# A change to a kernel

A Trainium2 kernel in raw Bass. Each change is traced through the code before it is run; then its result is given, and at the end why.

## The inputs

From the reference program:

~~~python
D_MODEL = 1024
BATCH = 1
SEQ = 2048
DEPTH = 1
CTX_LEN = 256
GRID_W = 64
D_INNER = 2 * D_MODEL
W_POOL = D_INNER // 2
W_SSD = D_INNER - W_POOL
POOL_WINDOWS = (2, 4, 8, 16)
N_POOL_GROUPS = len(POOL_WINDOWS)
POOL_GROUP_W = W_POOL // N_POOL_GROUPS
SSD_HEADDIM = 64
SSD_HEADS = W_SSD // SSD_HEADDIM
SSD_GROUPS = 4
SSD_HEADS_PER_GROUP = SSD_HEADS // SSD_GROUPS
D_STATE = 128
D_CONV = 4
CONV_LEFT = D_CONV // 2
CHUNK = 128
N_DIR = 2
GN = SSD_GROUPS * D_STATE
CONV_DIM = W_SSD + 2 * GN
OFF_POOL_Z = W_POOL
OFF_SSD_Z = 2 * W_POOL
OFF_XBC = 2 * W_POOL + W_SSD
OFF_DT = OFF_XBC + CONV_DIM
PROJ_DIM = OFF_DT + N_DIR * SSD_HEADS
EPS = 1e-6
_first_inputs = first_inputs
_narrow_inputs = first_inputs
CHUNK_2 = 64
D_MIX = D_MODEL
D_LRU = D_MIX // 2
D_ATTN = D_MIX - D_LRU
HEAD_DIM = 64
N_ATTN_HEADS = D_ATTN // HEAD_DIM
LRU_BLOCKS = 8
LRU_BLOCK_W = D_LRU // LRU_BLOCKS
CONV_W = 4
LRU_C = 8.0
Q_BLOCK = 128
N_IN = 2 * D_LRU + 4 * D_ATTN + N_ATTN_HEADS
def setup_inputs(seed=0):
    out = dict(first_inputs(seed))
    for name, value in second_inputs(seed + 1).items():
        if name != "x":
            out[name + "_2"] = value
    return out
def setup_inputs(seed=0):
    import zlib
    import numpy as np
    out = dict(_drawn_inputs(seed))
    spreads = {}
    factors = {'conv_b': 8.0, 'd_skip': 8.0, 'ssd_norm_w': 2.71, 'b_gate_a_2': 3.339}
    for name, (base, spread) in spreads.items():
        noise = np.random.default_rng([zlib.crc32(name.encode()), seed]).standard_normal(out[name].shape)
        drawn = base * np.exp(spread * noise) if base else spread * noise
        out[name] = __import__('jax').numpy.asarray(drawn.astype(out[name].dtype))
    for name, factor in factors.items():
        out[name] = (out[name] * factor).astype(out[name].dtype)
    return out
~~~

## The kernel

This version passes the check below. Parts that the changes do not touch are left out, as marked.

~~~python
from contextlib import ExitStack, contextmanager
import numpy as np
import concourse.bass as bass
from concourse import mybir
ALU = mybir.AluOpType
ACT = mybir.ActivationFunctionType
AX_X = mybir.AxisListType.X
F32 = mybir.dt.float32
F32R = mybir.dt.float32r
P = 128
D = 1024
KT = D // P
SEQ, CTX = 2048, 256
TOK = SEQ + CTX
LT, CT = SEQ // P, CTX // P
TT = LT + CT
CH = 512
NCH = SEQ // CH
EPS = 1e-6
W_HALF = 1024
HEADS, GROUPS, HPG, HD, NS = 16, 4, 4, 64, 128
NDH = 2 * HEADS
WINDOWS = (2, 4, 8, 16)
GRID_R, GRID_C = 32, 64
# ... lines 25 to 35 left out
        self.sem, self.base, self.local = sem, 0, 0
# ... lines 37 to 45 left out
        before = self.base + self.local
# ... lines 47 to 52 left out
class Kit:
    def __init__(self, nc):
        self.nc, self.in_use = nc, []
    def sbuf(self, ctx, name, shape, dt=F32):
        return ctx.enter_context(self.nc.sbuf_tensor(name, shape, dt))
    def psum(self, ctx, name, shape):
        return ctx.enter_context(self.nc.psum_tensor(name, shape, F32))
    def sem(self, name):
        self.in_use.append(self.nc.alloc_semaphore(name))
        return self.in_use[-1]
# ... lines 63 to 72 left out
        sb = lambda *args: kit.sbuf(ctx, *args)
# ... lines 74 to 322 left out
        self.turned, self.stored, self.func, self.scale, self.width = turned, stored, func, scale, width
# ... lines 324 to 327 left out
    def num(self, back=0):
        b = self.b0 - back
        return b if self.i is None else b + 2 * self.i
    def at(self, table, d=0):
        first = table[self.b0 + d]
        if self.i is None:
            return first
        rate = table[self.b0 + d + 2] - first
        for k in range(self.turns):
            assert table[self.b0 + d + 2 * k] == first + rate * k, (self.b0, d, k)
        return first + rate * self.i
RAW_W = 2 + SEQ + 3 + CTX + 1
CTX_AT = SEQ + 3
def project(nc, kit, a, s, name, kinds, plan, xT, w_dram, conv, has_ctx):
# ... lines 342 to 359 left out
    with ExitStack() as ctx:
        sb = lambda *args: kit.sbuf(ctx, *args)
# ... lines 362 to 389 left out
        def walk(eng, body, per=None):
# ... lines 391 to 403 left out
        with nc.Block() as block:
# ... lines 405 to 434 left out
                def body(w):
                    load_w(w, 2)
                    if kind_of[w.b0].how == "pool" and (w.b0 - kind_of[w.b0].first) % 2 == 0:
                        wait(sp, pool_ok, w.at(T_pool))
                        grp = (w.num() - kind_of[w.b0].first)
                        g0 = (w.b0 - kind_of[w.b0].first) // 2
                        g = g0 if w.i is None else g0 + w.i
                        if g0 == 0:
                            wait(sp, tok_out, 16 * T_tok[w.b0])
                        sp.dma_start(inv, a["inv_count"][g:g + 1, :].partition_broadcast(P) if isinstance(g, int)
                                     else a["inv_count"][bass.ds(g, 1), :].partition_broadcast(P)).then_inc(inv_in, 16)
                    if w.b0 >= 1:
                        stores(Where(w.b0 - 1, w.i, w.turns))
# ... lines 448 to 456 left out
            def _(act):
# ... lines 458 to 470 left out
                def body(w):
# ... lines 472 to 475 left out
                    for c in range(kd.chunks):
                        act.wait_ge(ch_ok, w.at(T_ch) + c + 1)
                        cols, width = chunk_cols(c)
# ... lines 479 to 495 left out
                        if kd.how == "conv":
                            at = conv.left + c * CH if c < NCH else conv.left + CTX_AT
# ... lines 498 to 500 left out
                        else:
                            at = c * CH if c < NCH else CTX_AT
                            act.activation(direct[n][:, at:at + width], src, kd.func,
                                           scale=kd.scale).then_inc(ev_ok, 1)
# ... lines 505 to 511 left out
            def _(v):
# ... lines 513 to 528 left out
                def step(ins):
                    dve.mark(ins)
                    v.wait_ge(dve.sem, dve.value)
                def conv_block(w):
# ... lines 533 to 535 left out
                    bias = conv.tab[:, bass.ds(conv.b_at + m, 1)] if w.i is not None \
# ... lines 537 to 547 left out
                def pool_block(w):
# ... lines 549 to 567 left out
                    rows = spans(box, u, GRID_R, lambda x, i, j: x[:, i:j, :])
# ... lines 569 to 573 left out
                def body(w):
                    kd = kind_of[w.b0]
                    low(w, 1)
                    if w.b0 >= 1:
                        read_groups(Where(w.b0 - 1, w.i, w.turns))
                    if kd.how == "conv":
                        conv_block(w)
                    if kd.how == "pool":
                        pool_block(w)
# ... lines 583 to 600 left out
            def _(pe):
                def turn(w, groups):
                    kd, n = kind_of[w.b0], w.b0 % 2
                    src = act_b if kd.how == "conv" else direct[n]
                    for g in groups:
                        if g == groups[0]:
                            if kd.how == "conv":
                                pe.wait_ge(silu_ok, w.at(T_conv, 1))
                            else:
                                pe.wait_ge(ev_ok, w.at(T_ch, 1))
                        wait(pe, te_ok, w.at(T_gr) + max(0, g - 2))
# ... lines 612 to 614 left out
                def body(w):
# ... lines 616 to 618 left out
                    for c in range(kd.chunks):
                        cols, width = chunk_cols(c)
                        if before is not None:
                            pe.wait_ge(ev_ok, w.at(T_ch, -1) + min(c, before.chunks - 1) + 1)
# ... lines 623 to 656 left out
def softplus(v, step, exp, out, x, t):
# ... lines 658 to 666 left out
    step(v.scalar_tensor_tensor(t[2], t[2], 1.0, t[0], ALU.add, ALU.mult))
    step(v.tensor_scalar(t[0], x, 0.0, None, ALU.max))
    step(v.scalar_tensor_tensor(out, t[2], 2.0, t[0], ALU.mult, ALU.add))
def ssd_decays(nc, kit, a, s, r):
    F = TT * NDH
    with ExitStack() as ctx:
        sb = lambda *args: kit.sbuf(ctx, *args)
        bias, alog = sb("dt_bias_row", [P, NDH]), sb("a_log_row", [P, NDH])
        xr, adt, tot = sb("dt_raw", [P, TT, NDH]), sb("adt", [P, TT, NDH]), sb("acum_end", [P, TT, NDH])
# ... lines 676 to 681 stand in the diff
        psE = kit.psum(ctx, "psE", [P, 2, 512])
        k = kit
# ... lines 684 to 690 stand in the diff
            def _(sp):
                for dst, src in ((bias[:], a["dt_bias"].partition_broadcast(P)), (alog[:], a["a_log"].partition_broadcast(P)),
                                 (xr[:], a["dt_tok"].rearrange("(t p) c -> p t c", p=P)),
                                 (sel[0][:], a["sel_last"]), (sel[1][:], a["sel_first"]),
# ... lines 695 to 705 stand in the diff
                act.activation(alog[:], alog[:], ACT.Exp).then_inc(e_done, 1)
                act.wait_ge(ek_ok, 1)
                act.activation(t[0][:], t[0][:], ACT.Exp).then_inc(e_done, 1)
                act.wait_ge(ac_ok, 4)
                act.activation(r.eac[:], r.acum[:], ACT.Exp).then_inc(e_done, 1)
                act.wait_ge(ek_ok, 2)
                act.activation(r.wst[:], t[0][:], ACT.Exp).then_inc(e_done, 1)
                act.activation(r.cdec[:], tot[:], ACT.Exp).then_inc(e_done, 1)
            @block.vector
            def _(v):
                def step(ins):
                    dve.mark(ins)
                    v.wait_ge(dve.sem, dve.value)
# ... lines 719 to 721 left out
                v.wait_ge(ld, 128)
# ... lines 723 to 735 left out
                v.tensor_tensor_scan(sums[:, 0, :], keepm[0][:], rows[:, 0, :], 0.0, ALU.mult, ALU.add).then_inc(scan_ok, 1)
                v.tensor_tensor_scan(sums[:, 1, ::-1], keepm[1][:, ::-1], rows[:, 1, ::-1], 0.0, ALU.mult,
                                     ALU.add).then_inc(scan_ok, 1)
                for d in range(2):
                    v.wait_ge(back_ok, d + 1)
                    v.tensor_copy(r.acum[:, :, d * HEADS:(d + 1) * HEADS],
                                  psB[:, d, 0:TT * HEADS].rearrange("p (t h) -> p t h", h=HEADS)).then_inc(ac_ok, 1)
                for d in range(2):
# ... lines 744 to 749 stand in the diff
                v.wait_ge(e_done, 4)
                v.tensor_tensor(r.wst[:], r.wst[:], r.dt[:], ALU.mult)
            @block.tensor
            def _(pe):
                pe.wait_ge(adt_ok, 1)
                for d in range(2):
                    for g in range(5):
                        q = 5 * d + g
# ... lines 758 to 762 left out
                for d in range(2):
                    pe.wait_ge(scan_ok, d + 1)
# ... lines 765 to 768 left out
                for d in range(2):
                    pe.wait_ge(ac_ok, d + 1)
                    pe.matmul(psE[:, d, 0:TT * HEADS].rearrange("p (t h) -> p t h", h=HEADS), sel[d][:],
                              r.acum[:, :, d * HEADS:(d + 1) * HEADS], start=True, stop=True).then_inc(end_ok, 1)
def heads_of(row):
    return row.unsqueeze(2).to_broadcast([P, HEADS, HD])
def by_head(t):
    return t.rearrange("p (h d) -> p h d", d=HD)
def ssd_states(nc, kit, a, s, r):
    STEPS = 19
    with ExitStack() as ctx:
        sb = lambda *args: kit.sbuf(ctx, *args)
        xs = [sb(f"st_xs{n}", [P, W_HALF]) for n in range(2)]
        bt = [sb(f"st_b{n}", [P, GROUPS * NS]) for n in range(2)]
        xw = [sb(f"st_xw{n}", [P, W_HALF]) for n in range(2)]
        mid = sb("st_mid", [P, W_HALF])
        psS = [kit.psum(ctx, f"psS{n}", [P, W_HALF]) for n in range(2)]
        k = kit
        ld = [k.sem(f"st_loaded{n}") for n in range(2)]
        zero_ok, xw_ok, s_ok, h_ok = (k.sem(f"st_{n}") for n in ("zeroed", "weighted", "summed", "state_ready"))
# ... lines 789 to 797 left out
        def walk(eng, body, count=0, tally=None):
# ... lines 799 to 810 left out
        with nc.Block() as block:
            @block.sync
            def _(sp):
                def load(j, n):
                    c = chunk(j)
                    if not isinstance(j, int) or j >= 2:
                        sp.wait_ge(s_ok, j - 1)
                    sp.dma_start(xs[n][:], tok(a["xs_tok"], c)).then_inc(ld[n], 16)
                    sp.dma_start(bt[n][:], tok(a["b_tok"], c)).then_inc(ld[n], 16)
# ... lines 820 to 827 left out
            def _(g):
                def body(j, half, n):
                    d = 0 if isinstance(j, int) and j >= 17 else 1
                    c = chunk(j)
                    weight = heads_of(one(r.wst, c)[:, d * HEADS:(d + 1) * HEADS])
                    g.wait_ge(ld[n], 32 * (half + 1))
                    if not isinstance(j, int) or j >= 2:
                        g.wait_ge(s_ok, j - 1)
                    g.tensor_tensor(by_head(xw[n][:]), by_head(xs[n][:]), weight, ALU.mult).then_inc(xw_ok, 1)
                walk(g, body)
            @block.tensor
            def _(pe):
                def body(j, half, n):
                    pe.wait_ge(xw_ok, j + 1)
                    if not isinstance(j, int) or j >= 2:
                        pe.wait_ge(h_ok, j - 1)
                    for grp in range(GROUPS):
                        mm = pe.matmul(psS[n][:, grp * 256:(grp + 1) * 256], bt[n][:, grp * NS:(grp + 1) * NS],
                                       xw[n][:, grp * 256:(grp + 1) * 256], start=True, stop=True)
                    mm.then_inc(s_ok, 1)
                walk(pe, body)
            @block.vector
            def _(v):
                v.memset(r.hb[:, 17, :], 0.0).then_inc(zero_ok, 1)
                v.memset(r.hf[0][:], 0.0).then_inc(zero_ok, 1)
                v.wait_ge(zero_ok, 2)
                def body(j, half, n):
                    c = chunk(j)
                    if isinstance(j, int) and j >= 17:
                        src, dst, d = r.hf[j - 17][:], r.hf[18 - j][:], 0
                    else:
                        src, dst, d = r.hb[:, c, :], r.hb[:, c - 1, :], 1
                    decay = heads_of(one(r.cdec, c)[:, d * HEADS:(d + 1) * HEADS])
                    v.wait_ge(s_ok, j + 1)
                    dve.mark(v.tensor_tensor(by_head(mid[:]), by_head(src), decay, ALU.mult))
                    v.wait_ge(dve.sem, dve.value)
                    v.tensor_tensor(dst, mid[:], psS[n][:], ALU.add).then_inc(h_ok, 1)
                    v.wait_ge(h_ok, j + 1)
                walk(v, body, 1, dve)
def ssd_outputs(nc, kit, a, s, r):
# ... lines 868 to 892 stand in the diff
            return t[c * P:(c + 1) * P, :] if isinstance(c, int) else t[bass.ds(c * P, P), :]
        def cols(t, c):
            t = t.rearrange("g n l -> n g l")
            return t[:, :, c * P:(c + 1) * P] if isinstance(c, int) else t[:, :, bass.ds(c * P, P)]
        def part(t, c, d):
            return t[:, c, d * HEADS:(d + 1) * HEADS]
# ... lines 899 to 1013 stand in the diff
                    pe.wait_ge(S["xw_ok"], c + 1)
                    if not first:
# ... lines 1016 to 1029 stand in the diff
                        pe.wait_ge(S["g_ok"], c)
                    offset(n, r.hf[n]).then_inc(S["off_f_ok"], 1)
                    pe.wait_ge(S["m_ok"], 2 * c + 2)
                    pe.wait_ge(S["xd_ok"], 3 * c + 3)
                    for q in range(2):
# ... lines 1035 to 1048 stand in the diff
                    early(2 * i + 2, i + 1, 0)
# ... lines 1050 to 1056 stand in the diff
        r = Names()
        r.dt, r.acum, r.eac, r.wst, r.cdec = (sb("ssd_" + n, [P, TT, NDH]) for n in ("dt", "acum", "eac", "wst", "cdec"))
        r.dskip = sb("ssd_dskip", [P, HEADS])
        ssd_decays(nc, kit, a, s, r)
        r.hb = sb("ssd_hb", [P, LT + 2, W_HALF])
        r.hf = [sb(f"ssd_hf{n}", [P, W_HALF]) for n in range(2)]
        ssd_states(nc, kit, a, s, r)
        ssd_outputs(nc, kit, a, s, r)
def walk_tiles(eng, body, tally=None, per=0):
# ... lines 1066 to 1084 left out
def mix_out(nc, kit, a, s):
    MT = 2 * KT
    with ExitStack() as ctx:
        sb = lambda *args: kit.sbuf(ctx, *args)
# ... lines 1089 to 1106 left out
        S = k.sems("m_", ("rows_in", "scaled", "w_hi_ok", "w_lo_ok", "ssq", "root4", "gs", "yp", "hi_p", "hi_g", "lo_p", "lo_g",
                  "pool", "turn_g", "turn_h", "half", "r", "sq", "root", "x1", "mv", "root2", "hn", "ev_a", "ev_v",
                  "d_in", "zp_in", "g_in", "x_in", "x1_out", "h2_out", "sum_ok"))
        p_in = [k.sem(f"m_piece_loaded{n}") for n in range(4)]
        dve = Tally(k.sem("m_dve_chain"))
        with nc.Block() as block:
            @block.sync
            def _(sp):
# ... lines 1115 to 1122 left out
                def load(t):
# ... lines 1124 to 1131 left out
                    sp.dma_start(g[:], rows_at(a["g_tok"], t)).then_inc(S["g_in"], 16)
# ... lines 1133 to 1135 left out
                def body(t, n):
                    if not ends(t) and not (isinstance(t, int) and t == LT - 2):
                        load(t + 2)
                    sp.wait_ge(S["x1"], t + 1)
                    if not ends(t):
                        sp.dma_start(xt[:], rows_at(a["x"], t + 1)).then_inc(S["x_in"], 16)
                    sp.dma_start(rows_at(a["x1"], t), rt[:]).then_inc(S["x1_out"], 16)
# ... lines 1143 to 1158 left out
            def _(act):
                for q in range(MT):
                    v_at = V_PSCALE + q if q < KT else V_SNORM + q - KT
                    act.wait_ge(S["scaled"], q + 1)
                    act.activation(w_hi[:, q, :], piece[q % 4][:], ACT.Copy,
                                   scale=s.cols1[:, v_at:v_at + 1]).then_inc(S["w_hi_ok"], 1)
                def squares(t):
# ... lines 1166 to 1173 left out
                    act.activation(st4[:, 1, :], st4[:, 0, :], ACT.Sqrt, scale=1.0 / 256,
                                   bias=s.eps[:, 0:1]).then_inc(S["root4"], 1)
# ... lines 1176 to 1182 left out
                def evacuate(t):
# ... lines 1184 to 1186 left out
                    for q in range(KT // 2):
                        ins = act.activation(tiles(h2t)[:, q, :], psH[:, q, :], ACT.Identity,
                                             scale=s.mod2[:, 1, q:q + 1], bias=s.mod2[:, 0, q:q + 1])
                    ins.then_inc(S["ev_a"], 1)
                def body(t, n):
                    if not ends(t):
                        squares(t + 1)
                        highs(t + 1, 1 - n)
                    if not starts(t):
                        evacuate(t - 1)
                    act.wait_ge(S["r"], 2 * (t + 1))
                    for q in range(2):
                        ins = act.activation(hn[:, q * CH:(q + 1) * CH], rt[:, q * CH:(q + 1) * CH], ACT.Square,
                                             accum_out=st1[:, q:q + 1])
                        ins.then_inc(S["sq"], 1)
                    act.wait_ge(S["sum_ok"], t + 1)
                    act.activation(st1[:, 3:4], st1[:, 2:3], ACT.Sqrt, scale=1.0 / D, bias=s.eps[:, 0:1]).then_inc(S["root"], 1)
                    act.wait_ge(S["mv"], t + 1)
                    act.activation(st1[:, 5:6], mv[:, 1:2], ACT.Sqrt, bias=s.eps[:, 1:2]).then_inc(S["root2"], 1)
# ... lines 1206 to 1211 left out
                def step(ins):
                    dve.mark(ins)
                    v.wait_ge(dve.sem, dve.value)
# ... lines 1215 to 1289 left out
            def _(pe):
                def front(t, n):
# ... lines 1292 to 1323 left out
                def body(t, n):
                    half(t, n, 0)
                    if not ends(t):
                        front(t + 1, 1 - n)
                    if not starts(t):
                        turned_norm(t - 1)
                    half(t, n, 1)
# ... lines 1331 to 1335 left out
def split_h2(nc, kit, a, hT):
    hi, lo = hT
    with ExitStack() as ctx:
        h = [kit.sbuf(ctx, f"h2_raw{n}", [P, SEQ]) for n in range(2)]
        ld = [kit.sem(f"h2_loaded{n}") for n in range(2)]
# ... lines 1341 to 1373 left out
def lru(nc, kit, a, s):
    NT = W2 // P
    with ExitStack() as ctx:
        sb = lambda *args: kit.sbuf(ctx, *args)
        xc, rr, ii, rt, zr = (sb(f"l_{n}", [P, NT, SEQ]) for n in ("xc", "gate_a", "gate_x", "root", "zr"))
        inv = [sb(f"l_inv{n}", [P, SEQ]) for n in range(2)]
        dec = [sb(f"l_decay{n}", [P, SEQ]) for n in range(2)]
# ... lines 1381 to 1383 left out
        ones = sb("l_ones", [P, 2])
# ... lines 1385 to 1388 left out
        S = k.sems("l_", ("w_zero", "w_in", "gate", "sig", "ask", "exp", "halfc", "tanh", "root", "ix", "u", "h",
                          "sq", "hz", "out", "sum", "rms"))
        x_in, z_in = [k.sem(f"l_x_loaded{n}") for n in range(NT)], k.sem("l_z_loaded")
# ... lines 1392 to 1455 left out
                def step(ins):
                    dve.mark(ins)
                    v.wait_ge(dve.sem, dve.value)
# ... lines 1459 to 1483 left out
        sb = lambda *args: kit.sbuf(ctx, *args)
# ... lines 1485 to 1487 left out
        rows, one, sums = sb("f_rows", [NH2, SEQ]), sb("f_ones", [NH2, SEQ]), sb("f_sums", [NH2, SEQ])
        whole = sb("f_scaled", [NH2, SEQ])
        parts = [sb(f"f_part{n}", [NH2, SEQ], F32R) for n in range(2)]
        S = kit.sems("f_", ("fl_in", "ask", "exp", "soft", "soft_out", "rows_in", "sums", "out"))
# ... lines 1492 to 1511 left out
                def step(ins):
                    dve.mark(ins)
                    v.wait_ge(dve.sem, dve.value)
# ... lines 1515 to 1525 left out
                v.tensor_copy(parts[0][:], whole[:]).then_inc(S["sums"], 1)
                v.wait_ge(S["sums"], 1)
                v.tensor_tensor(parts[1][:], whole[:], parts[0][:].bitcast(F32), ALU.subtract).then_inc(S["sums"], 1)
def attention(nc, kit, a, s, y):
    VD, QT = HD2 + 1, SEQ // P
# ... lines 1531 to 1539 left out
    with ExitStack() as ctx:
        sb = lambda *args: kit.sbuf(ctx, *args)
        rk, rq = sb("t_k_raw", [P, SEQ]), sb("t_q_raw", [P, SEQ])
        KA, QA = ([sb(f"t_{m}{n}", [P, SEQ], F32R) for n in range(2)] for m in ("KA", "QA"))
        KB, QB = ([sb(f"t_{m}{n}", [KB_ROWS, SEQ], F32R) for n in range(2)] for m in ("KB", "QB"))
# ... lines 1545 to 1548 left out
        causal, full = sb("t_causal", [P, 2, P]), sb("t_full", [P, P])
        ident_r, mask_q, mask_k = sb("t_ident", [P, P], F32R), sb("t_mask_q", [P, P], F32R), sb("t_mask_k", [P, 2 * P], F32R)
# ... lines 1551 to 1553 left out
        psS = [kit.psum(ctx, f"t_psS{n}", [P, 2, CH]) for n in range(2)]
        psO = kit.psum(ctx, "t_psO", [VD, CH])
        psX = kit.psum(ctx, "t_psX", [P, CH])
        turned_y = psX[:, 0:4 * VD].rearrange("p (t d) -> p t d", d=VD)
        S = kit.sems("t_", ("tables_in", "ready", "raw_in", "act_split", "dve_split", "first", "first_read", "max",
                            "x_turned", "x_read", "logits", "prob", "pv", "out_read", "spare"))
        row_in = [kit.sem(f"t_rows_loaded{n}") for n in range(2)]
# ... lines 1561 to 1569 left out
        with nc.Block() as block:
# ... lines 1571 to 1589 left out
                def rows(h, n):
                    g.dma_start(KM[n][HD2:HD2 + 2, :], a["forget"][h]).then_inc(row_in[n], 16)
                    g.dma_start(KB[n][HD2:HD2 + 2, :], a["forget"][h]).then_inc(row_in[n], 16)
                    g.dma_start(va[n][:, :, 0:HD2], heads_v[h]).then_inc(row_in[n], 16)
# ... lines 1594 to 1716 left out
            def _(v):
                def step(ins):
                    dve.mark(ins)
                    v.wait_ge(dve.sem, dve.value)
                def split(h, n, k):
                    cols = slice(k % 2 * (SEQ // 2), (k % 2 + 1) * (SEQ // 2))
# ... lines 1723 to 1787 left out
                v.tensor_copy(mask_k[:, 0:P], full[:]).then_inc(S["ready"], 1)
# ... lines 1789 to 1800 left out
def out2(nc, kit, a, s, y):
    NT = W2 // P
    with ExitStack() as ctx:
        sb = lambda *args: kit.sbuf(ctx, *args)
        w_hi, w_lo = sb("o_w_hi", [P, 2 * NT, D], F32R), sb("o_w_lo", [P, 2 * NT, D], F32R)
        gate, gain, bias = (sb(f"o_{n}", [P, D]) for n in ("gate", "gain", "bias"))
# ... lines 1807 to 1816 left out
        bn, mv, st = sb("o_bn", [P, 2, 6]), sb("o_mv", [P, 2]), sb("o_st", [P, 2])
        psA, psR = (kit.psum(ctx, f"o_ps{n}", [P, 2, CH]) for n in "AR")
        psG = [kit.psum(ctx, f"o_psG{n}", [P, NT, P]) for n in range(2)]
        S = kit.sems("o_", ("rows_in", "scaled", "w_hi", "w_lo", "za_in", "za", "sq", "root", "ya", "turn", "hi_r",
                            "hi_a", "lo_r", "lo_a", "prod", "res", "mv", "root2", "norm", "y"))
# ... lines 1822 to 1824 left out
        half = LT // 2
        def walk(eng, body, tally=None, per=0):
# ... lines 1827 to 1838 left out
        def late(t):
            return not isinstance(t, int) or t >= 2
        with nc.Block() as block:
# ... lines 1842 to 1855 left out
                def body(t, i, n):
                    sp.wait_ge(S["y"], t + 1)
                    sp.dma_start(rows_at(a["out"], t), x[n][:]).then_inc(out[n], 16)
                    if not isinstance(t, int) or t < LT - 2:
                        sp.wait_ge(out[n], 16 * (i + 1))
                        load(t + 2, n)
# ... lines 1862 to 1867 left out
                def body(t, i, n):
                    g.wait_ge(S["norm"], t + 1)
                    g.tensor_tensor(x[n][:], x[n][:], bias[:], ALU.add).then_inc(S["y"], 1)
# ... lines 1871 to 1873 left out
            def _(act):
                for q in range(2 * NT):
                    v_at = V2_NLRU + q
                    act.wait_ge(S["scaled"], q + 1)
                    act.activation(w_hi[:, q, :], piece[q % 2][:], ACT.Copy,
                                   scale=s.cols2[:, v_at:v_at + 1]).then_inc(S["w_hi"], 1)
# ... lines 1880 to 1894 left out
                def body(t, i, n):
                    if not ends(t):
                        highs(t + 1, i + n, 1 - n)
                    act.wait_ge(S["mv"], t + 1)
                    act.activation(st[:, 0:1], mv[:, 1:2], ACT.Sqrt, bias=s.eps[:, 1:2]).then_inc(S["root2"], 1)
# ... lines 1900 to 1903 left out
                def step(ins):
                    dve.mark(ins)
                    v.wait_ge(dve.sem, dve.value)
# ... lines 1907 to 1968 left out
                def body(t, i, n):
                    if not ends(t):
                        turn(t + 1, 1 - n)
                    pe.wait_ge(S["lo_r"], t + 1)
                    pe.wait_ge(S["lo_a"], t + 1)
                    if not starts(t):
                        pe.wait_ge(S["res"], t)
                    for m, acc in enumerate((psR, psA)):
                        for h in range(2):
                            for q in range(m * NT, (m + 1) * NT):
                                for j, (yy, w) in enumerate(((yh, w_hi), (yh, w_lo), (yl, w_hi))):
                                    mm = pe.matmul(acc[:, h, :], yy[n][:, q, :], w[:, q, h * CH:(h + 1) * CH],
                                                   start=(q == m * NT and j == 0), stop=(q == (m + 1) * NT - 1 and j == 2))
                        mm.then_inc(S["prod"], 1)
# ... lines 1983 to 1985 left out
def packed(inputs):
    i = {k: np.asarray(v) for k, v in inputs.items()}
    tiles = lambda v: np.ascontiguousarray(v.reshape(-1, P).T)
    def rows(w):
        return w.reshape(-1, P, w.shape[1]).transpose(1, 0, 2)
# ... lines 1991 to 2010 left out
    upper = (r[:, None] <= r[None, :]).astype(f)
    return {
        "x": i["x"][0], "ctx": i["ctx"][0], "cols1": cols1, "cols2": cols2, "ident": np.eye(P, dtype=f),
        "c3": np.ascontiguousarray(c3.reshape(KT, P, 3).transpose(1, 0, 2)),
        "wada": blocks(wada, 256), "gate_bias": np.concatenate([i["b_ada"][0, 2 * D:], i["b_ada_2"][0, 2 * D:]]).reshape(8, 256),
        "w_in": blocks(w_in, P), "w_in_2": blocks(w_in_2, P), "inv_count": inv,
        "sel_last": np.outer(r == P - 1, np.ones(P)).astype(f), "sel_first": np.outer(r == 0, np.ones(P)).astype(f),
        "keep_fwd": np.tile((np.arange(TOK) % P != 0).astype(f), (HEADS, 1)),
# ... lines 2019 to 2024 stand in the diff
        "pool_w": np.ascontiguousarray(i["pool_w"][0].reshape(4, 2, P, 256).transpose(2, 0, 1, 3)),
        "w_out": np.ascontiguousarray(rows(i["w_out"][0])), "final_norm": i["final_norm_w"].reshape(1, D),
        "b_fgate": np.repeat(i["b_fgate_2"][0], P // NH2).reshape(P, 1),
        "w_gate_a": i["w_gate_a_2"][0], "w_gate_x": i["w_gate_x_2"][0],
        "w_out_2": np.ascontiguousarray(rows(i["w_out_2"][0])),
        "ln_gain": i["ln_gain_2"][0].reshape(1, D), "ln_bias": i["ln_bias_2"][0].reshape(1, D),
    }
# ... lines 2032 to 2038 stand in the diff
def tables(nc, kit, a, s):
    ok = kit.sem("tables_loaded")
    with nc.Block() as block:
        @block.sync
        def _(sp):
            for dst, src in ((s.cols1, a["cols1"]), (s.cols2, a["cols2"]), (s.ident, a["ident"])):
                sp.dma_start(dst[:], src).then_inc(ok, 16)
            sp.wait_ge(ok, 48)
# ... lines 2047 to 2051 left out
    kit, s = Kit(nc), Names()
    with ExitStack() as keep:
        s.cols1, s.cols2 = kit.sbuf(keep, "cols1", [P, P]), kit.sbuf(keep, "cols2", [P, 64])
        s.ident = kit.sbuf(keep, "ident", [P, P])
# ... lines 2056 to 2087 left out
~~~

## The check

Each version is built for the chip and then run in the instruction-level simulator with its race detector on. The run must end, and the outputs must be finite and agree with the reference within bounds. A version can fail by a data race, a semaphore race, a deadlock, NaN or inf, wrong values, a read of memory that it has not written, or a refusal by the build. The simulator fills memory that was never written with NaN and refuses most reads of bytes that still belong to an earlier tile.

## Change 1, to the kernel above

~~~diff
--- before.py
+++ after.py
@@ -676,6 +676,7 @@
         t = [sb(f"sp_tmp{n}", [P, TT, NDH]) for n in range(3)]
         sel = [sb(f"sel_{n}", [P, P]) for n in ("last", "first")]
         rows, sums = sb("adt_rows", [HEADS, 2, TOK]), sb("acum_rows_sb", [HEADS, 2, TOK])
+        parts = [sb(f"acum_part{n}", [HEADS, 2, TOK], F32R) for n in range(2)]
         keepm = [sb(f"chunk_keep{n}", [HEADS, TOK]) for n in range(2)]
         psA = [kit.psum(ctx, f"psA{n}", [HEADS, 4, P]) for n in range(2)]
         psB = kit.psum(ctx, "psB", [P, 2, 512])
@@ -684,7 +685,7 @@
         ld, ek_ok, e_done = k.sem("d_loaded"), k.sem("d_exp_asked"), k.sem("d_exp_done")
         adt_ok, tr_ok, rd_ok = k.sem("d_adt_ready"), k.sem("d_rows_turned"), k.sem("d_rows_read")
         scan_ok, back_ok, ac_ok, end_ok = (k.sem(n) for n in ("d_scanned", "d_sums_turned", "d_acum_ready", "d_ends_ready"))
-        st = k.sem("d_rows_stored")
+        st, part_ok = k.sem("d_rows_stored"), k.sem("d_part_ready")
         dve = Tally(k.sem("d_dve_chain"))
         with nc.Block() as block:
             @block.sync
@@ -695,11 +696,12 @@
                                  (keepm[0][:], a["keep_fwd"]), (keepm[1][:], a["keep_bwd"]),
                                  (r.dskip[:], a["d_skip"].partition_broadcast(P))):
                     sp.dma_start(dst, src).then_inc(ld, 16)
-                sp.wait_ge(scan_ok, 2)
-                for d in range(2):
-                    sp.dma_start(a["acum_rows"][:, d * HEADS:(d + 1) * HEADS, :].rearrange("t h l -> h t l"),
-                                 sums[:, d].rearrange("h (t l) -> h t l", l=P)).then_inc(st, 16)
-                sp.wait_ge(st, 32)
+                for m in range(2):
+                    sp.wait_ge(part_ok, m + 1)
+                    for d in range(2):
+                        sp.dma_start(a["acum_rows"][m, :, d * HEADS:(d + 1) * HEADS, :].rearrange("t h l -> h t l"),
+                                     parts[m][:, d].rearrange("h (t l) -> h t l", l=P).bitcast(F32)).then_inc(st, 16)
+                sp.wait_ge(st, 64)
             @block.scalar
             def _(act):
                 act.wait_ge(ld, 128)
@@ -744,6 +746,10 @@
                     v.wait_ge(end_ok, d + 1)
                     v.tensor_copy(tot[:, :, d * HEADS:(d + 1) * HEADS],
                                   psE[:, d, 0:TT * HEADS].rearrange("p (t h) -> p t h", h=HEADS)).then_inc(ac_ok, 1)
+                v.wait_ge(scan_ok, 2)
+                v.tensor_copy(parts[0][:], sums[:]).then_inc(part_ok, 1)
+                v.wait_ge(part_ok, 1)
+                v.tensor_tensor(parts[1][:], sums[:], parts[0][:].bitcast(F32), ALU.subtract).then_inc(part_ok, 1)
                 v.wait_ge(ac_ok, 4)
                 step(v.tensor_tensor(t[0][:], tot[:], r.acum[:], ALU.subtract))
                 v.nop().then_inc(ek_ok, 1)
@@ -868,25 +874,27 @@
     with ExitStack() as ctx:
         sb = lambda *args: kit.sbuf(ctx, *args)
         two = lambda name, shape: [sb(f"{name}{n}", shape) for n in range(2)]
-        rowb, xs, bt, zt = two("y_decay", [P, NDH, P]), two("y_xs", [P, W_HALF]), two("y_b", [P, 512]), two("y_z", [P, W_HALF])
+        dec, xs, bt, zt = two("y_decay", [P, NDH, P]), two("y_xs", [P, W_HALF]), two("y_b", [P, 512]), sb("y_z", [P, W_HALF])
+        seg_r, seg_l = sb("y_seg_r", [10, NDH * P], F32R), sb("y_seg_l", [10, 8, P], F32R)
         bT, cT = two("y_bT", [P, GROUPS, P]), two("y_cT", [P, GROUPS, P])
         xd = two("y_xd", [P, 2, W_HALF])
-        xw, xk = two("y_xw", [P, W_HALF]), sb("y_xskip", [P, W_HALF])
-        cbm = two("y_cb", [P, 2, GROUPS, P])
-        y, t2 = two("y_out", [P, W_HALF]), sb("y_t2", [P, W_HALF])
-        mid = sb("y_mid", [P, W_HALF])
-        tri = sb("y_masks", [P, 2, P])
+        xw, xk = sb("y_xw", [P, W_HALF]), sb("y_xskip", [P, W_HALF])
+        cb = two("y_cb", [P, GROUPS, P])
+        y, tmp = sb("y_out", [P, W_HALF]), sb("y_tmp", [P, W_HALF])
+        tri, tri_r = sb("y_masks", [P, 2, P]), sb("y_masks_r", [P, 2, P], F32R)
+        ident_r = sb("y_ident", [P, P], F32R)
         psCB = kit.psum(ctx, "psCB", [P, GROUPS, P])
+        psE = kit.psum(ctx, "psSeg", [P, 4, P])
         psS = kit.psum(ctx, "psSt", [P, W_HALF])
         psY = kit.psum(ctx, "psY", [P, W_HALF])
         psO = kit.psum(ctx, "psO", [P, W_HALF])
         k = kit
-        names = ("xw_ok", "xd_ok", "cb_ok", "cbm_ok", "s_ok", "h_ok", "segf_ok", "expf_ok", "expb_ok", "m_ok",
-                 "off_f_ok", "off_b_ok", "t1_ok", "t2_ok", "yd_ok", "g_ok", "relu_ok")
+        names = ("xw_ok", "xd_ok", "cb_ok", "cbm_ok", "s_ok", "h_ok", "seg_ok", "exp_ok", "m_ok", "ready",
+                 "off_f_ok", "off_b_ok", "t1_ok", "t2_ok", "yd_ok", "g_ok")
         S = k.sems("y_", names)
         ld = [k.sem(f"y_loaded{n}") for n in range(2)]
-        st = [k.sem(f"y_stored{n}") for n in range(2)]
-        mk_in = k.sem("y_masks_loaded")
+        st, z_in = k.sem("y_stored"), k.sem("y_z_loaded")
+        mk_in, const_in, row_in = k.sem("y_masks_loaded"), k.sem("y_seg_constants_loaded"), k.sem("y_seg_rows_loaded")
         dve = Tally(k.sem("y_dve_chain"))
         NC = LT
         def tokens(t, c):
@@ -899,115 +907,134 @@
         with nc.Block() as block:
             @block.sync
             def _(sp):
-                sp.dma_start(tri[:, 0], a["upper"]).then_inc(mk_in, 16)
-                sp.dma_start(tri[:, 1], a["lower"]).then_inc(mk_in, 16)
+                sp.dma_start(tri[:, 0], a["causal_turned"]).then_inc(mk_in, 16)
+                sp.dma_start(tri[:, 1], a["causal"]).then_inc(mk_in, 16)
                 def load(c, n):
-                    row = a["acum_rows"][c:c + 1] if isinstance(c, int) else a["acum_rows"][bass.ds(c, 1)]
-                    sp.dma_start(rowb[n][:].rearrange("p h l -> p (h l)"),
-                                 row.rearrange("o h l -> o (h l)").partition_broadcast(P)).then_inc(ld[n], 16)
                     for dst, src in ((xs[n][:], tokens(a["xs_tok"], c)), (bt[n][:], tokens(a["b_tok"], c)),
-                                     (zt[n][:], tokens(a["z_tok"], c)), (bT[n][:], cols(a["bT"], c)), (cT[n][:], cols(a["cT"], c))):
+                                     (bT[n][:], cols(a["bT"], c)), (cT[n][:], cols(a["cT"], c))):
                         sp.dma_start(dst, src).then_inc(ld[n], 16)
-                def store(c, n):
+                def store(c, n, last=False):
                     sp.wait_ge(S["g_ok"], c + 1)
-                    sp.dma_start(tokens(a["g_tok"], c), y[n][:]).then_inc(st[n], 16)
+                    sp.dma_start(tokens(a["g_tok"], c), y[:]).then_inc(st, 16)
+                    if not last:
+                        sp.dma_start(zt[:], tokens(a["z_tok"], c + 1)).then_inc(z_in, 16)
                 load(0, 0)
+                sp.dma_start(zt[:], tokens(a["z_tok"], 0)).then_inc(z_in, 16)
                 load(1, 1)
                 with sp.Fori(0, NC // 2 - 1) as i:
                     for n in range(2):
                         store(2 * i + n, n)
                         load(2 * i + n + 2, n)
                 for n in range(2):
-                    store(NC - 2 + n, n)
-                for n in range(2):
-                    sp.wait_ge(st[n], 16 * NC // 2)
+                    store(NC - 2 + n, n, n == 1)
+                sp.wait_ge(st, 16 * NC)
             @block.gpsimd
             def _(g):
-                with g.Fori(0, NC // 2) as i:
+                def rows(c):
+                    at = (lambda m: a["acum_rows"][m, c]) if isinstance(c, int) else \
+                        (lambda m: a["acum_rows"][m, bass.ds(c, 1)].rearrange("o h l -> (o h) l"))
+                    for m in range(2):
+                        g.dma_start(seg_r[m:m + 1, :].rearrange("o (h l) -> o h l", l=P),
+                                    at(m).rearrange("(o h) l -> o h l", o=1)).then_inc(row_in, 16)
+                        g.dma_start(seg_l[2 + 4 * m:6 + 4 * m], at(m).rearrange("(q j) l -> j q l", j=4)).then_inc(row_in, 16)
+                def body(c, half, n, last):
+                    g.wait_ge(ld[n], 80 * (half + 1))
+                    if not isinstance(c, int) or c > 0:
+                        g.wait_ge(S["s_ok"], c)
+                    g.tensor_tensor(by_head(xw[:]), by_head(xs[n][:]), heads_of(part(r.wst, c, 0)),
+                                    ALU.mult).then_inc(S["xw_ok"], 1)
+                    for d in range(2):
+                        g.tensor_tensor(by_head(xd[n][:, d, :]), by_head(xs[n][:]), heads_of(part(r.dt, c, d)),
+                                        ALU.mult).then_inc(S["xd_ok"], 1)
+                    if not isinstance(c, int) or c > 0:
+                        g.wait_ge(S["t1_ok"], c)
+                    g.tensor_tensor(by_head(xk[:]), by_head(xs[n][:]), heads_of(r.dskip[:]),
+                                    ALU.mult).then_inc(S["xd_ok"], 1)
+                    if isinstance(c, int) and c == 0:
+                        g.wait_ge(S["seg_ok"], 8)
+                    if not last:
+                        rows(c + 1)
+                g.dma_start(seg_r[:], a["seg_r"]).then_inc(const_in, 16)
+                g.dma_start(seg_l[:], a["seg_l"]).then_inc(const_in, 16)
+                g.wait_ge(const_in, 32)
+                rows(0)
+                for n in range(2):
+                    body(n, 0, n, False)
+                with g.Fori(1, NC // 2 - 1) as i:
                     for n in range(2):
-                        c = 2 * i + n
-                        g.wait_ge(ld[n], 96 * (i + 1))
-                        g.tensor_tensor(by_head(xw[n][:]), by_head(xs[n][:]), heads_of(part(r.wst, c, 0)),
-                                        ALU.mult).then_inc(S["xw_ok"], 1)
-                        for d in range(2):
-                            g.tensor_tensor(by_head(xd[n][:, d, :]), by_head(xs[n][:]), heads_of(part(r.dt, c, d)),
-                                            ALU.mult).then_inc(S["xd_ok"], 1)
-                        g.wait_ge(S["t1_ok"], c)
-                        g.tensor_tensor(by_head(xk[:]), by_head(xs[n][:]), heads_of(r.dskip[:]),
-                                        ALU.mult).then_inc(S["xd_ok"], 1)
+                        body(2 * i + n, i, n, False)
+                for n in range(2):
+                    body(NC - 2 + n, NC // 2 - 1, n, n == 1)
             @block.scalar
             def _(act):
-                with act.Fori(0, NC // 2) as i:
+                def body(c, half, n):
+                    for q in range(8):
+                        act.wait_ge(S["seg_ok"], 8 * c + q + 1)
+                        if q == 0 and (not isinstance(c, int) or c > 1):
+                            act.wait_ge(S["yd_ok"], c - 1)
+                        act.activation(dec[n][:, 4 * q:4 * q + 4, :], psE[:], ACT.Exp).then_inc(S["exp_ok"], 1)
+                for n in range(2):
+                    body(n, 0, n)
+                with act.Fori(1, NC // 2) as i:
                     for n in range(2):
-                        c = 2 * i + n
-                        act.wait_ge(ld[n], 96 * (i + 1))
-                        for h in range(HEADS, NDH):
-                            ins = act.activation(rowb[n][:, h, :], rowb[n][:, h, :], ACT.Relu, scale=-1.0,
-                                                 bias=r.acum[:, c, h:h + 1])
-                        ins.then_inc(S["relu_ok"], 1)
-                        act.wait_ge(S["relu_ok"], c + 1)
-                        act.activation(rowb[n][:, HEADS:NDH, :], rowb[n][:, HEADS:NDH, :], ACT.Exp,
-                                       scale=-1.0).then_inc(S["expb_ok"], 1)
-                        act.wait_ge(S["segf_ok"], c + 1)
-                        act.activation(rowb[n][:, 0:HEADS, :], rowb[n][:, 0:HEADS, :], ACT.Exp).then_inc(S["expf_ok"], 1)
+                        body(2 * i + n, i, n)
             @block.vector
             def _(v):
                 def step(ins):
                     dve.mark(ins)
                     v.wait_ge(dve.sem, dve.value)
                 def front(c, half, n):
-                    v.wait_ge(ld[n], 96 * (half + 1))
-                    for h in range(HEADS):
-                        ins = v.tensor_scalar(rowb[n][:, h, :], rowb[n][:, h, :], r.acum[:, c, h:h + 1], 0.0,
-                                              ALU.subtract, ALU.min)
-                    ins.then_inc(S["segf_ok"], 1)
                     v.wait_ge(S["cb_ok"], c + 1)
-                    for d in range(2):
-                        ins = v.tensor_tensor(cbm[n][:, d], psCB[:], tri[:, d].unsqueeze(1).to_broadcast([P, GROUPS, P]),
-                                              ALU.mult)
-                        ins.then_inc(S["cbm_ok"], 1)
+                    v.tensor_copy(cb[n][:], psCB[:]).then_inc(S["cbm_ok"], 1)
                     if not isinstance(c, int) or c > 0:
                         v.wait_ge(S["h_ok"], c)
-                    step(v.tensor_tensor(by_head(mid[:]), by_head(r.hf[n][:]), heads_of(part(r.cdec, c, 0)), ALU.mult))
+                    step(v.tensor_tensor(by_head(tmp[:]), by_head(r.hf[n][:]), heads_of(part(r.cdec, c, 0)), ALU.mult))
                     v.wait_ge(S["s_ok"], c + 1)
                     if not isinstance(c, int) or c > 0:
                         v.wait_ge(S["off_f_ok"], c)
-                    v.tensor_tensor(r.hf[1 - n][:], mid[:], psS[:], ALU.add).then_inc(S["h_ok"], 1)
-                    for d, e in enumerate((S["expf_ok"], S["expb_ok"])):
-                        v.wait_ge(e, c + 1)
-                        v.wait_ge(S["cbm_ok"], 2 * c + d + 1)
-                        m = rowb[n][:, d * HEADS:(d + 1) * HEADS, :].rearrange("p (g q) l -> p g q l", g=GROUPS)
-                        v.tensor_tensor(m, m, cbm[n][:, d].unsqueeze(2).to_broadcast([P, GROUPS, HPG, P]),
+                    v.tensor_tensor(r.hf[1 - n][:], tmp[:], psS[:], ALU.add).then_inc(S["h_ok"], 1)
+                def products(c, n):
+                    v.wait_ge(S["cbm_ok"], c + 1)
+                    for d in range(2):
+                        v.wait_ge(S["exp_ok"], 8 * c + 4 * d + 4)
+                        m = dec[n][:, d * HEADS:(d + 1) * HEADS, :].rearrange("p (g q) l -> p g q l", g=GROUPS)
+                        v.tensor_tensor(m, m, cb[n][:].unsqueeze(2).to_broadcast([P, GROUPS, HPG, P]),
                                         ALU.mult).then_inc(S["m_ok"], 1)
                 def back(c, half, n):
                     v.wait_ge(S["off_f_ok"], c + 1)
-                    if not isinstance(half, int) or half > 0:
-                        v.wait_ge(st[n], 16 * half)
-                    step(v.tensor_tensor(by_head(y[n][:]), by_head(psO[:]), heads_of(part(r.eac, c, 0)), ALU.mult))
+                    if not isinstance(c, int) or c > 0:
+                        v.wait_ge(st, 16 * c)
+                    step(v.tensor_tensor(by_head(y[:]), by_head(psO[:]), heads_of(part(r.eac, c, 0)), ALU.mult))
                     v.wait_ge(S["yd_ok"], c + 1)
-                    v.tensor_tensor(y[n][:], y[n][:], psY[:], ALU.add).then_inc(S["t1_ok"], 1)
+                    v.tensor_tensor(y[:], y[:], psY[:], ALU.add).then_inc(S["t1_ok"], 1)
                     v.wait_ge(S["off_b_ok"], c + 1)
-                    step(v.tensor_tensor(by_head(t2[:]), by_head(psO[:]), heads_of(part(r.eac, c, 1)), ALU.mult))
-                    step(v.tensor_tensor(y[n][:], y[n][:], t2[:], ALU.add))
-                    v.tensor_tensor(y[n][:], y[n][:], zt[n][:], ALU.mult).then_inc(S["g_ok"], 1)
+                    v.wait_ge(S["h_ok"], c + 1)
+                    step(v.tensor_tensor(by_head(tmp[:]), by_head(psO[:]), heads_of(part(r.eac, c, 1)), ALU.mult))
+                    step(v.tensor_tensor(y[:], y[:], tmp[:], ALU.add))
+                    v.wait_ge(z_in, 16 * (c + 1))
+                    v.tensor_tensor(y[:], y[:], zt[:], ALU.mult).then_inc(S["g_ok"], 1)
                 v.wait_ge(mk_in, 32)
+                v.tensor_copy(tri_r[:], tri[:]).then_inc(S["ready"], 1)
+                v.tensor_copy(ident_r[:], s.ident[:]).then_inc(S["ready"], 1)
                 front(0, 0, 0)
+                products(0, 0)
                 front(1, 0, 1)
                 back(0, 0, 0)
+                products(1, 1)
                 with v.Fori(1, NC // 2) as i:
                     with dve.turn(i - 1, 8, NC // 2 - 1):
-                        front(2 * i, i, 0)
-                        back(2 * i - 1, i - 1, 1)
-                        front(2 * i + 1, i, 1)
-                        back(2 * i, i, 0)
+                        for n in range(2):
+                            front(2 * i + n, i, n)
+                            back(2 * i + n - 1, i, 1 - n)
+                            products(2 * i + n, n)
                 back(NC - 1, NC // 2 - 1, 1)
             @block.tensor
             def _(pe):
                 def early(c, half, n):
-                    pe.wait_ge(ld[n], 96 * (half + 1))
+                    pe.wait_ge(ld[n], 80 * (half + 1))
                     first = isinstance(c, int) and c == 0
                     if not first:
-                        pe.wait_ge(S["cbm_ok"], 2 * c)
+                        pe.wait_ge(S["cbm_ok"], c)
                     for g in range(GROUPS):
                         mm = pe.matmul(psCB[:, g, :], bT[n][:, g, :], cT[n][:, g, :], start=True, stop=True)
                     mm.then_inc(S["cb_ok"], 1)
@@ -1016,14 +1043,23 @@
                         pe.wait_ge(S["h_ok"], c)
                     for g in range(GROUPS):
                         mm = pe.matmul(psS[:, g * 256:(g + 1) * 256], bt[n][:, g * NS:(g + 1) * NS],
-                                       xw[n][:, g * 256:(g + 1) * 256], start=True, stop=True)
+                                       xw[:, g * 256:(g + 1) * 256], start=True, stop=True)
                     mm.then_inc(S["s_ok"], 1)
                 def offset(c, state):
                     for g in range(GROUPS):
                         mm = pe.matmul(psO[:, g * 256:(g + 1) * 256], cT[c][:, g, :], state[:, g * 256:(g + 1) * 256],
                                        start=True, stop=True)
                     return mm
-                def late(c, n):
+                def exponents(c, q):
+                    if q == 0:
+                        pe.wait_ge(row_in, 64 * (c + 1))
+                    if not isinstance(c, int) or c > 0 or q > 0:
+                        pe.wait_ge(S["exp_ok"], 8 * c + q)
+                    out = psE[:].rearrange("p h l -> p (h l)")
+                    pe.matmul(out, seg_l[:, q, :], seg_r[:, q * CH:(q + 1) * CH], start=True, stop=False)
+                    pe.matmul(psE[:], ident_r[:], tri_r[:, q // 4].unsqueeze(1).to_broadcast([P, 4, P]), start=False,
+                              stop=True).then_inc(S["seg_ok"], 1)
+                def late(c, n, last=False):
                     first = isinstance(c, int) and c == 0
                     if not first:
                         pe.wait_ge(S["h_ok"], c)
@@ -1035,14 +1071,19 @@
                         pe.matmul(psY[:, q * CH:(q + 1) * CH], s.ident[:], xk[:, q * CH:(q + 1) * CH],
                                   start=True, stop=False, skip_group_check=True)
                         for h in range(8 * q, 8 * q + 8):
+                            if not last and h % 2 == 0:
+                                exponents(c + 1, h // 2)
                             for d in range(2):
-                                mm = pe.matmul(psY[:, h * HD:(h + 1) * HD], rowb[n][:, d * HEADS + h, :],
+                                mm = pe.matmul(psY[:, h * HD:(h + 1) * HD], dec[n][:, d * HEADS + h, :],
                                                xd[n][:, d, h * HD:(h + 1) * HD], start=False,
                                                stop=(h == 8 * q + 7 and d == 1), skip_group_check=True)
                     mm.then_inc(S["yd_ok"], 1)
                     pe.wait_ge(S["t1_ok"], c + 1)
                     offset(n, r.hb[:, c, :]).then_inc(S["off_b_ok"], 1)
+                pe.wait_ge(S["ready"], 2)
                 early(0, 0, 0)
+                for q in range(8):
+                    exponents(0, q)
                 with pe.Fori(0, NC // 2 - 1) as i:
                     early(2 * i + 1, i, 1)
                     late(2 * i, 0)
@@ -1050,7 +1091,7 @@
                     late(2 * i + 1, 1)
                 early(NC - 1, NC // 2 - 1, 1)
                 late(NC - 2, 0)
-                late(NC - 1, 1)
+                late(NC - 1, 1, True)
 def ssd(nc, kit, a, s):
     with ExitStack() as ctx:
         sb = lambda *args: kit.sbuf(ctx, *args)
@@ -2019,6 +2060,9 @@
         "keep_bwd": np.tile((np.arange(TOK) % P != P - 1).astype(f), (HEADS, 1)),
         "upper": upper, "lower": np.ascontiguousarray(upper.T),
         "causal": ((upper.T - 1) * 1e30).astype(f),
+        "seg_r": np.concatenate([np.zeros((2, NDH * P)),
+                                 np.tile(-1.0 * (np.arange(NDH * P) // P % 4 == np.arange(4)[:, None]), (2, 1))]).astype(f),
+        "seg_l": np.ones((10, 8, P), f),
         "causal_turned": np.ascontiguousarray(((upper - 1) * 1e30).astype(f)),
         "dt_bias": i["dt_bias"][0].reshape(1, NDH), "a_log": i["a_log"][0].reshape(1, NDH),
         "d_skip": i["d_skip"][0].reshape(1, HEADS),
@@ -2032,7 +2076,7 @@
 SCRATCH = {"gate_rows": [P, 2 * D],
            "xs_tok": [TOK, W_HALF], "b_tok": [TOK, GROUPS * NS], "z_tok": [SEQ, W_HALF], "dt_tok": [TOK, NDH],
            "bT": [4, P, SEQ], "cT": [4, P, SEQ], "zpT": [8, P, SEQ], "dT": [8, P, SEQ],
-           "acum_rows": [TT, NDH, P], "g_tok": [SEQ, W_HALF],
+           "acum_rows": [2, TT, NDH, P], "g_tok": [SEQ, W_HALF],
            "x1": [SEQ, D], "h2T": [KT, P, SEQ],
            "xcT": [4, P, SEQ], "zrT": [4, P, SEQ], "qkT": [8, P, SEQ], "va_tok": [SEQ, 2 * W2], "flT": [1, NH2, SEQ],
            "softf": [P, P], "forget": [NH2, 2, SEQ], "hzT": [4, P, SEQ]}
~~~

### Trace

1. The hunks in order.
- `ssd_decays`: adds `parts` (two F32R tiles `[16, 2, 2304]`) and semaphore `part_ok`.
- SP of `ssd_decays`: stores both parts to `acum_rows[m, ...]`, four DMAs, final wait `st` 64.
- DVE of `ssd_decays`: a rounding copy and a subtraction.
- `ssd_outputs` allocation: `rowb` becomes `dec`; new `seg_r`, `seg_l`, `tri_r`, `ident_r`, `psE` (PSUM); `zt`, `xw`, `y` become single; `cbm` becomes `cb`; `mid` and `t2` merge into `tmp`; semaphores `seg_ok`, `exp_ok`, `ready`, `z_in`, `const_in`, `row_in`, a single `st`.
- SP: `load` loses `rowb` and `zt`; z is loaded in `store`.
- Pool: row loads, a peeled loop, waits on `ld[n]` of 80.
- ACT: eight exponentials per chunk from `psE`.
- DVE: `front`, `products`, `back`.
- PE: `early` waits for 80; new `exponents`, interleaved in `late`.
- `packed` adds `seg_r` and `seg_l`; `acum_rows` gains a leading 2.

2. Decay parts. `v.tensor_copy(parts[0][:], sums[:])` follows `v.wait_ge(scan_ok, 2)`, so both scans are complete. The subtraction follows `v.wait_ge(part_ok, 1)`. SP waits for `part_ok` 1, then 2, before the stores, which view the parts as F32 on both sides, so no cast is asked of SP. Four stores give 64, the final wait. Closed.

3. PSUM in `ssd_outputs`: `psCB` 1 bank, `psE` 1, `psS`, `psY` and `psO` 2 each. That is 8 of 8, and `psE` shares its bank with nothing. Fits.

4. SBUF is near the limit, so bytes per partition are added. New set: `dec` 32768, `xs` 8192, `bt` 4096, `zt` 4096, `seg_r` 16384, `seg_l` 4096, `bT` 4096, `cT` 4096, `xd` 16384, `xw` 4096, `xk` 4096, `cb` 4096, `y` 4096, `tmp` 4096, `tri` 1024, `tri_r` 1024, `ident_r` 512. Sum 117248. Held by `ssd`: 5 x 2304 + 64 + 18 x 4096 + 8192 = 93504. The printed `cols1`, `cols2` and `ident` take 1280. Total 212032 of about 208 KiB (about 212,800), leaving about 800. The old set was 115712, so growth is 1536. The small persistent tiles (`eps`, `mod2` and the like) are in lines left out. It fits on the printed lines, with a residual risk.

5. Are the new operands legal? `seg_r` and `seg_l` are F32R, filled from F32 DRAM tensors by `g.dma_start`. The Trainium skill's DMA page says a float32r destination always casts and that casts belong to GpSimd's queue, which is the queue used. `tri_r` and `ident_r` are written by DVE copies. The segment matmul contracts 10 partitions on both operands and writes 512 columns, one bank. Closed.

6. Do the exponents mean the same thing? For group q, column (j, l), partition p: rows 0 and 1 contribute hi + lo of `acum` at l; rows 2..9 contribute minus hi and lo of head 4q+j at p. The result is acum[l] - acum[p]. Adding `causal_turned` for q < 4 gives -1e30 where p > l, and `causal` for the other direction; Exp gives 0 there. This matches the removed masks. Closed.

7. Row loads. `rows(c)` adds 4 x 16 = 64 to `row_in`, and PE waits for `64 * (c + 1)`. `rows(1)` waits for `seg_ok` 8, so chunk 0's operands have been read. For c = 1, `rows(2)` follows `t1_ok` 1, which DVE raises after `yd_ok` 1; `late(0)` holds all of `exponents(1)` before that. One set is in flight at a time. Closed.

8. Chunk loads: does `load` raise `ld[n]` as far as the waits ask? The loop is now `for dst, src in ((xs[n][:], ...), (bt[n][:], ...), (bT[n][:], ...), (cT[n][:], ...))`, each `.then_inc(ld[n], 16)`. That is four DMAs, 64 per load. The old one had `rowb` plus five, six DMAs, 96, which agreed with the old `96 * (half + 1)`. The new waits are `g.wait_ge(ld[n], 80 * (half + 1))` and `pe.wait_ge(ld[n], 80 * (half + 1))`. Eighty would suit five DMAs. The two removed from `load` are `rowb` and `zt`; z now raises `z_in`.

9. Could another increment supply the missing 16? In the SP block `zt` uses `z_in`, the masks use `mk_in`, the store uses `st`. On Pool the constants use `const_in` and the rows `row_in`. Nothing else printed for this function raises `ld[n]`.

10. First trip. SP issues `load(0, 0)`, z(0) and `load(1, 1)`: `ld[0]` = 64 and `ld[1]` = 64. It enters `store(0, 0)` and stops at `sp.wait_ge(S["g_ok"], 1)`. Only after that would `load(2, 0)` raise `ld[0]` to 128.
Pool issues the constants and `rows(0)`, then in `body(0, 0, 0, False)` waits for `ld[0]` >= 80 with 64 present. It stops before raising `xw_ok`.
PE passes `ready` 2 and stops in `early(0, 0, 0)` at the same 80, so `cb_ok` stays 0.
DVE stops in `front(0, 0, 0)` at `cb_ok` 1. ACT stops at `seg_ok` 1.
`g_ok` needs DVE's `back(0)`, which needs PE; PE needs SP's next load; that load needs `g_ok`. The cycle is closed on every schedule.

11. Remaining places. `tmp`: `back(0)` waits only for `h_ok` 1, though `front(1)`'s add, which raises it to 2, also reads `tmp`. Is the overwrite unordered? Between them stands `step(...)` on `y`, a later DVE instruction whose completion is awaited; the skill states that the VectorE queue is strict FIFO, so the add has finished its read. Closed.
`dec[n]`: ACT at c > 1 waits for `yd_ok` c-1, after `late(c-2)` has read it. Closed.
`zt` and `y`: z(c+1) is issued after `g_ok` c+1, and `back(c)` waits for `st` 16c. Closed.
`psE`: group q waits for `exp_ok` 8c+q, so the previous group has been evacuated. Closed.

12. Weighing. The `ld[n]` shortage, 64 against 80, stops SP, Pool and PE at chunk 0 whatever the timing, before any output of this stage. No race was found ahead of it. The one thing that could come earlier is a build refusal for space, with about 800 bytes left before the unseen small tiles. The forecast is a hang in `ssd_outputs`.

Verdict before the run: it deadlocks (chance of passing: 3 in 100).

### Result

The version deadlocked.

~~~text
DeadlockException: Deadlock detected!
simulate(): machine quiescent with 58 timeline(s) still parked — deadlock:
  core 0 I-15915: parked on SemWait { wait: SyncWait { sync_type: semaphore, id: 135, ant_name: Some("y_g_ok"), wait_mode: sem_ge_reg, wait_value: None, wait_reg: Some("SP_tmp_6497") }, receive_overhead_ns: 0 }
  core 0 I-6571: parked on SemWait { wait: SyncWait { sync_type: semaphore, id: 136, ant_name: Some("y_loaded0"), wait_mode: sem_ge_imm, wait_value: Some(80), wait_reg: None }, receive_overhead_ns: 35 }
  core 0 I-6695: parked on SemWait { wait: SyncWait { sync_type: semaphore, id: 126, ant_name: Some("y_seg_ok"), wait_mode: sem_ge_imm, wait_value: Some(1), wait_reg: None }, receive_overhead_ns: 8 }
[cut]
~~~

## Trying a fix

Steps 8 to 10 found this fault. The message's `y_loaded0` wait for 80 is that of `early(0, 0, 0)` or `body(0, 0, 0, False)`, with 64 raised; `y_seg_ok` 1 is ACT's wait, and `y_g_ok` is SP's in `store`. Both 80s must become 64.

~~~diff
--- before.py
+++ after.py
@@ -939,5 +939,5 @@
                         g.dma_start(seg_l[2 + 4 * m:6 + 4 * m], at(m).rearrange("(q j) l -> j q l", j=4)).then_inc(row_in, 16)
                 def body(c, half, n, last):
-                    g.wait_ge(ld[n], 80 * (half + 1))
+                    g.wait_ge(ld[n], 64 * (half + 1))
                     if not isinstance(c, int) or c > 0:
                         g.wait_ge(S["s_ok"], c)
@@ -1032,5 +1032,5 @@
             def _(pe):
                 def early(c, half, n):
-                    pe.wait_ge(ld[n], 80 * (half + 1))
+                    pe.wait_ge(ld[n], 64 * (half + 1))
                     first = isinstance(c, int) and c == 0
                     if not first:
~~~

Four loads of 16 now meet each wait exactly, and the next load into the same buffers follows `g_ok`, after both engines' waits, so no later increment can fill a count early. The build has accepted the space. The eight steps per trip match `dve.turn`. What the hang may have hidden is a detector complaint about the shared `tmp`, whose reader in `front(c + 1)` is covered by queue order and a later awaited step, or a value error in the rounded segment sums. Both look unlikely. Chance of passing: 87 in 100.

The patched version passed the check.

The run confirms that 64 per load meets both waits and that the stage then completes with values inside the bounds; the patched version was not run on a chip. The patch cures the fault: each wait asks for exactly what the loads into its slot have raised by then, four DMAs of 16 for each load, with no order added and nothing of the change given up. The two hunks were run only together. The hidden complaints that the forecast named did not appear.

## Why change 1 failed

The rule, from the code and the message: a wait must not exceed what can be raised before it. Before the change, six DMAs of 16 in `load` matched the waits for 96 on Pool, ACT, DVE and PE. The next load into a slot follows `g_ok`, so it cannot fill an earlier count. A chip would hang too: the cycle is in the program, and the Trainium skill's page on hangs names unsatisfiable semaphore waits as a cause.

The trace in hindsight. Step 8 decided it, by counting four DMAs, 64, against the wait of 80; step 9 excluded another printed source and step 10 traced the cycle. All three hold.

Step 4 rested partly on left-out lines ("residual risk", about 800 bytes). The failing version reached simulation and the patched version passed with the same allocations, so space is settled. The conclusions of steps 5, 6, 7 and 11, on operands, exponents, row loads and buffer reuse, are supported by that pass in the simulator; behaviour on a chip was not run.

To carry over. When a change alters how many DMAs raise a semaphore, add up the increments that can arrive before each wait on it, here 16 for each DMA of a load, and compare the sum with the count that the wait asks for.
